# A change to a kernel

A Trainium2 kernel in raw Bass. Each change is traced through the code before it is run; then its result is given, and at the end why.

## The inputs

From the reference program:

~~~python
D_MODEL = 1024
BATCH = 1
SEQ = 512
DEPTH = 2
N_MIX_HEADS = 16
HEAD_DIM = D_MODEL // N_MIX_HEADS
N_HEADS_DIL = 6
DILATED_PAIRS = ((128, 1), (512, 4), (2048, 16))
N_HEADS_DIFF = 4
DIFF_QK_DIM = HEAD_DIM // 2
N_HEADS_SB = 6
D_MIX = (N_HEADS_DIL + N_HEADS_DIFF + N_HEADS_SB) * HEAD_DIM
IN_SIZES = (N_HEADS_DIL * HEAD_DIM,) * 3 + (N_HEADS_DIFF * 2 * DIFF_QK_DIM,) * 2 + (N_HEADS_DIFF * HEAD_DIM,) + (N_HEADS_SB * HEAD_DIM,) * 3
D_IN = sum(IN_SIZES)
D_FF = 2816
Q_BLOCK = 128
NORM_EPS = 1e-6
N_NORMS = 6
D_MIX_2 = D_MODEL
HG_WIDTH = D_MIX_2 // 2
HG_HEAD_DIM = 128
HG_HEADS = HG_WIDTH // HG_HEAD_DIM
HG_CHUNK = 64
NSA_WIDTH = D_MIX_2 - HG_WIDTH
NSA_HEAD_DIM = 64
NSA_HEADS = NSA_WIDTH // NSA_HEAD_DIM
NSA_KV_GROUPS = 2
NSA_HPG = NSA_HEADS // NSA_KV_GROUPS
CMP_BLOCK = 32
CMP_STRIDE = 16
CMP_HIDDEN = 128
SLC_BLOCK = 64
SLC_TOPK = 16
SLC_LOCAL = 2
WINDOW = 512
Q_BLOCK_2 = 64
N_BUCKETS = 32
MAX_DISTANCE = 128
ALPHA = (2.0 * DEPTH) ** 0.25
def setup_inputs(seed=0):
    out = dict(first_inputs(seed))
    for name, value in second_inputs(seed + 1).items():
        if name != "x":
            out[name + "_2"] = value
    return out
def setup_inputs(seed=0):
    import zlib
    import numpy as np
    out = dict(_drawn_inputs(seed))
    spreads = {}
    factors = {'diff_subln_gain': 3.321,
     'hg_lb_param_2': 4.544,
     'hg_norm_w_2': 8.0,
     'cmp_pos_k_2': 64.0,
     'cmp_pos_v_2': 47.011,
     'rel_bias_2': 8.0}
    for name, (base, spread) in spreads.items():
        noise = np.random.default_rng([zlib.crc32(name.encode()), seed]).standard_normal(out[name].shape)
        drawn = base * np.exp(spread * noise) if base else spread * noise
        out[name] = __import__('jax').numpy.asarray(drawn.astype(out[name].dtype))
    for name, factor in factors.items():
        out[name] = (out[name] * factor).astype(out[name].dtype)
    return out
~~~

## The kernel

This version passes the check below. Parts that the changes do not touch are left out, as marked.

~~~python
from contextlib import ExitStack
import math
import numpy as np
import concourse.bass as bass
from concourse import mybir
F32 = mybir.dt.float32
F32R = mybir.dt.float32r
BF16 = mybir.dt.bfloat16
ALU = mybir.AluOpType
ACT = mybir.ActivationFunctionType
AX_X = mybir.AxisListType.X
P = 128
S = 512
NT = S // P
D = 1024
KD = D // P
FF = 2816
KF = FF // P
DEPTH = 2
NSLOT = 2
WIDE = KD * P
# ... lines 22 to 28 left out
DIL, DIFF, SB = 6, 4, 6
DH = 64
QA, KA, QB, KB, QC, KC = 0, 3, 6, 8, 10, 13
HG = 4
NSA = 8
LEVELS = 7
CMP_END = 31
NCMP = 31
# ... lines 37 to 41 left out
    def take(self, n):
        a = self.at
        self.at += n
        assert self.at <= self.width, (self.at, self.width)
        return self.tensor[:, a:self.at]
def triangle(a):
    return [0, 512, 896, 1152][a]
def build(nc, t):
    ctx = ExitStack()
    with ctx:
        def sb(name, shape, dt=F32):
            return ctx.enter_context(nc.sbuf_tensor(name, shape, dt))
        bank = [ctx.enter_context(nc.psum_tensor(f"bank{i}", [P, 512], F32)) for i in range(8)]
# ... lines 55 to 70 left out
        M = 27136
# ... lines 72 to 74 left out
        MW = ((nc.sbuf_usable_end - base) // 4 - M - S) // 16 * 16
        acc = at("acc", M + MW, [P, S])[:, :]
        mix = at("mix", M, [P, MW])
        projT = mix[:, 0:16 * S].rearrange("p (c s) -> p c s", c=16)
        nsem = {}
# ... lines 80 to 82 left out
        slot_in = [sem(f"slot_in{i}") for i in range(NSLOT)]
        w_hi = sem("w_hi")
        w_lo = sem("w_lo")
        slots_done = sem("slots_done")
        xsq_ready = sem("xsq_ready")
# ... lines 88 to 91 left out
        h_hi = sem("h_hi")
        gsteps = sem("gsteps")
        o_hi = sem("o_hi")
        tab_in = sem("tab_in")
        g_free = sem("g_free")
        silu_ready = sem("silu_ready")
        sq_ready = sem("sq_ready")
        sq_used = sem("sq_used")
# ... lines 100 to 103 left out
        h_ready = sem("h_ready")
        par_in = sem("par_in")
        par_ready = sem("par_ready")
        seq = sem("seq")
        io = sem("io")
        r_steps = sem("r_steps")
        tp_free = sem("tp_free")
        vp_free = sem("vp_free")
        s_ready = sem("s_ready")
        p_max = sem("p_max")
        p_exp = sem("p_exp")
        p_rec = sem("p_rec")
        p_norm = sem("p_norm")
# ... lines 117 to 132 left out
        y_done = sem("y_done")
        c_ready = sem("c_ready")
        w_in1 = sem("w_in1")
# ... lines 136 to 138 left out
        c_out = sem("c_out")
        c_done = sem("c_done")
# ... lines 141 to 164 left out
        sc = Layout(work, 3072)
        sq = sc.take(2 * S).rearrange("p (b s) -> p b s", b=2)
# ... lines 167 to 172 left out
        OFF, ONES, BLK, NEGL, IDENT, SUF, MASK = 0, 1, 2, 3, 4, 5, 6
        onesD, blk64, negL, ident, negones = (mats[:, i, :] for i in (ONES, BLK, NEGL, IDENT, OFF))
        def slot_sem(eng, n, i=0, per=0):
            eng.wait_ge(slot_in[n % NSLOT], i * (16 * per // NSLOT) + 16 * (n // NSLOT + 1))
        def landed(eng, n, i=0, per=0):
# ... lines 178 to 183 left out
        def load(eng, n, src, width, i=0, per=0):
# ... lines 185 to 187 left out
        def stream(eng, layer, arr, first, count, n0, width):
            def src(k):
                return arr[bass.ds(layer, 1), bass.ds(k, 1), :, 0:width].rearrange("a b p n -> (a b p) n")
            head = max(0, NSLOT - n0)
            for k in range(head):
                load(eng, n0 + k, src(first + k), width)
            loops = (count - head) // NSLOT
            if loops:
                with eng.Fori(0, loops) as i:
                    for k in range(head, head + NSLOT):
                        load(eng, n0 + k, src(i * NSLOT + (first + k)), width, i, NSLOT)
            for k in range(head + loops * NSLOT, count):
                load(eng, n0 + k, src(first + k), width)
# ... lines 201 to 206 left out
        def hi(eng, n, width=WIDE, i=0, per=0):
# ... lines 208 to 213 left out
        def lo(eng, n, width=WIDE, i=0, per=0):
# ... lines 215 to 221 left out
        def width(n):
            return widths[n] if n < len(widths) else WIDE
# ... lines 224 to 226 left out
        def add_squares(eng, r, m, i=0, per=0):
            eng.wait_ge(sq_ready, i * per + (8 * r + m + 1))
            if m == 0:
                eng.tensor_copy(acc, sq[:, 0, :]).then_inc(sq_used, 1)
# ... lines 231 to 242 stand in the diff
        def pe_stat_out(eng, r):
            eng.wait_ge(sq_used, 8 * r + 8 + 2)
            eng.matmul(bank[6][:, :], onesD, acc, start=True, stop=True).then_inc(stat_ready, 1)
        def pe_stat_in(eng, p, columns=False):
# ... lines 247 to 252 left out
        def act_root(eng, q, eps, on=6):
# ... lines 254 to 282 left out
        def dve_post(eng, q, n, g, h0=None, gains=None):
# ... lines 284 to 293 left out
        def pair_of(eng, n, out0, out1, h0):
            landed(eng, n + 1)
            for kc in range(KD):
                eng.wait_ge(h_ready, h0 + kc + 1)
                for u, out in enumerate((out0, out1)):
                    mm = product(eng, out, n + u, kc * P, (kc + 1) * P, hH[:, kc, :], hL[:, kc, :],
# ... lines 300 to 302 left out
        def pe_ffn(eng, c, n0, h0, free, stat=None):
            def slot(i, k, u):
                n = n0 + 2 * k + u
                landed(eng, n, i, 4)
                for kc in range(KD):
                    mm = product(eng, bank[k + 2 * u][:, :], n, kc * P, (kc + 1) * P,
# ... lines 309 to 322 left out
            n1 = n0 + 2 * KF
            def down(m, i=0, per=0, first=False):
                free(eng, m, i, per)
                kc = 0
                for s, tiles_ in enumerate(DOWN):
                    n = n1 + 3 * m + s
                    landed(eng, n, i, 3 * per)
                    for b in range(tiles_):
                        if first and kc in (0, KF - 2, KF - 1):
                            eng.wait_ge(g_free, KF * (c + 1) + 2 - (2, 1, 0)[(0, KF - 2, KF - 1).index(kc)])
                        mm = product(eng, bank[4 + m % 2][:, :], n, b * P, (b + 1) * P,
                                     guH[:, kc, :], guL[:, kc, :], kc == 0, kc == KF - 1)
                        kc += 1
                    mm.then_inc(slots_done, 1)
            down(0, first=True)
            down(1)
            with eng.Fori(0, 3) as i:
                down(2, i, 2)
                down(3, i, 2)
        def rms_free(q):
# ... lines 343 to 359 stand in the diff
                    eng.wait_ge(g_free, i * 2 + (KF * c + k + 1))
                    eng.wait_ge(slots_done, i * 4 + (n0 + 2 * k + 1))
# ... lines 362 to 366 left out
            if stat is not None:
# ... lines 368 to 410 left out
        def dve_ffn(eng, c, n0, scaled):
            steps = 3 if scaled else 2
            with eng.Fori(0, KF // 2) as i:
                for k in range(2):
# ... lines 415 to 427 left out
                    eng.tensor_tensor(full, tmp[:, k, :], up, ALU.mult).then_inc(gsteps, 1)
                    eng.wait_ge(gsteps, i * (2 * steps) + (g + 1))
                    eng.tensor_copy(at_h, full).then_inc(gsteps, 1)
                    eng.wait_ge(gsteps, i * (2 * steps) + (g + 2))
                    eng.tensor_tensor(at_l, full, at_h, ALU.subtract).then_inc(g_free, 1)
# ... lines 433 to 439 stand in the diff
                pair_of(eng, n0, bank[0][:, :], bank[1][:, :], h0)
                j = a + 2
            for j in range(j, z):
                if j >= banks:
                    eng.wait_ge(tp_free, j - banks + 1)
                n = n0 + j - a
                landed(eng, n)
                for kc in range(KD):
                    mm = product(eng, bank[j % banks][:, :], n, kc * P, (kc + 1) * P,
# ... lines 449 to 457 left out
        def act_proj_T(eng, n0, a, z, place, scale, forget):
            for j in range(a, z):
                n = n0 + j - a
                eng.wait_ge(slots_done, n + 1)
                p = place(j)
                eng.activation(projT[:, p, :], bank[j % 2][:, :], ACT.Copy, scale=scale(p)).then_inc(tp_free, 1)
                hi(eng, n + 2, width(n + 2))
                if forget:
                    act_forget(eng, j - a)
# ... lines 467 to 473 stand in the diff
                landed(eng, n)
                for k in range(count):
# ... lines 476 to 481 stand in the diff
                        mm = eng.matmul(out, y, a, start=False, stop=(kc == KD - 1))
                    kc += 1
                mm.then_inc(slots_done, 1)
        def dve_proj_N(eng, n0, banks, dst, w=512, slots=4, scale=None):
            eng.wait_ge(slots_done, n0 + slots)
            for b in range(NT):
                if scale is None:
                    eng.tensor_copy(dst[:, b, :], bank[banks[b]][:, 0:w]).then_inc(vp_free, 1)
                else:
                    eng.tensor_scalar(dst[:, b, :], bank[banks[b]][:, 0:w], scale[:, b:b + 1], None,
                                      ALU.mult).then_inc(vp_free, 1)
        V1 = yT[:, :, :].rearrange("p c s -> p (c s)").rearrange("p (b n) -> p b n", b=NT)
        sc = Layout(mix, MW)
# ... lines 495 to 506 stand in the diff
        lamcol, negcol = small[:, 96:97], small[:, 97:98]
        subg = small[:, 98:99]
# ... lines 509 to 511 left out
        units = [(h, i) for h in range(DIL + DIFF) for i in range(NT)]
        maps = []
        for u, (h, i) in enumerate(units):
            maps += [(u, 0)] + ([(u, 1)] if h >= DIL else [])
        first_map = [next(k for k, (v, _) in enumerate(maps) if v == u) for u in range(len(units))]
        def operands(h, w):
            if h < DIL:
                lo = (h % 2) * DH
                return QA + h // 2, KA + h // 2, lo, lo + DH
            g = h - DIL
            lo = (g % 2) * DH + w * 32
# ... lines 523 to 529 stand in the diff
                q, kk, lo, hi = operands(h, w)
                if k >= 3:
                    eng.wait_ge(p_max, k - 2)
                eng.matmul(bank[k % 3][:, 0:(i + 1) * P], projT[lo:hi, q, i * P:(i + 1) * P],
# ... lines 534 to 545 stand in the diff
                eng.wait_ge(p_back, NT * (h + 1))
                if h % 2 == 0 and pair >= 2:
                    eng.wait_ge(o_taken, pair - 1)
                lo = (h % 2) * DH
                for j in range(NT):
                    mm = eng.matmul(bank[5 + 2 * (pair % 2)][lo:lo + DH, j * P:S],
                                    V1[:, j, h * DH:(h + 1) * DH], probT[:, h % 2, j, j * P:S],
# ... lines 553 to 559 stand in the diff
                        scores(k)
                        k += 1
                if 0 <= u - LAG < len(units):
                    turn(u - LAG)
                v = u - LAG - 1
                if v >= 0 and v % NT == NT - 1:
                    pv(v // NT)
                    if v // NT == DIL + 1 or v // NT == DIL + 3:
                        pair = v // NT // 2
                        eng.wait_ge(d_sq, pair - 2)
                        eng.matmul(bank[6][:, :], blk64, dsq, start=True, stop=True).then_inc(d_sum, 1)
# ... lines 571 to 603 stand in the diff
                if pair < DIL // 2:
                    eng.wait_ge(o_hi, pair + 1)
                    eng.tensor_tensor(hL[:, pair, :], b, hH[:, pair, :], ALU.subtract).then_inc(o_taken, 1)
                else:
# ... lines 608 to 623 stand in the diff
                if 1 <= u <= len(units):
                    post(u - 1)
        def act_soft(eng):
            def back(u):
                h, i = units[u]
                eng.wait_ge(p_turn, u + 1)
                if h >= 2 and i == 0:
                    eng.wait_ge(o_ready, h - 1)
                eng.activation(probT[:, h % 2, 0:i + 1, i * P:(i + 1) * P],
                               bank[3 + u % 2][:, 0:(i + 1) * P].rearrange("p (j s) -> p j s", j=i + 1),
                               ACT.Copy).then_inc(p_back, 1)
            def take(pair):
                eng.wait_ge(o_ready, 2 * pair + 2)
                b = bank[5 + 2 * (pair % 2)][:, :]
                if pair < DIL // 2:
                    eng.activation(hH[:, pair, :], b, ACT.Copy).then_inc(o_hi, 1)
                    return
                n = pair - DIL // 2
                eng.activation(dsq, b, ACT.Square).then_inc(d_sq, 1)
                eng.wait_ge(d_sum, n + 1)
                if n:
                    eng.wait_ge(o_taken, DIL // 2 + n)
                eng.activation(lnv, bank[6][:, :], ACT.Ln, bias=EPS_RMS).then_inc(d_rs, 1)
# ... lines 647 to 666 stand in the diff
                eng.wait_ge(o_taken, m + 1)
# ... lines 668 to 674 left out
        def pe_stick(eng):
            eng.wait_ge(p_back, len(units))
            eng.wait_ge(o_taken, 5)
            def z(h):
# ... lines 679 to 681 left out
                for a in (0, 1, 3, 2):
                    c0, c1 = zcols(a, a * P, S)
                    eng.matmul(zb(h, a)[:, c0:c1], projT[lo:lo + DH, kk, a * P:(a + 1) * P],
                               projT[lo:lo + DH, q, a * P:S], start=(a != 3), stop=False,
                               skip_group_check=True)
                    mm = eng.matmul(zb(h, a)[:, c0:c0 + P], matsb[:, 0, :], matsb[:, 1, :],
                                    start=False, stop=True, skip_group_check=True)
                mm.then_inc(z_ready, 1)
            def cum(h):
                eng.wait_ge(z_sp, 4 * (h + 1))
                for a in (0, 1, 3, 2):
                    for b in range(a, NT):
                        c0, c1 = zcols(a, b * P, S)
                        mm = eng.matmul(zb(h, a)[:, c0:c1], negL if a == b else negones,
# ... lines 696 to 698 left out
            def pv(h):
# ... lines 700 to 703 left out
                for a in range(NT):
                    mm = eng.matmul(bank[7][lo:lo + DH, a * P:S], V1[:, a, 640 + h * DH:640 + (h + 1) * DH],
# ... lines 706 to 718 left out
            def take(pair):
                eng.wait_ge(o_hi, DIL // 2 + pair + 1)
                eng.tensor_tensor(hL[:, 5 + pair, :], bank[7][:, :], hH[:, 5 + pair, :],
                                  ALU.subtract).then_inc(o_taken, 1)
# ... lines 723 to 756 left out
            def take(pair):
                eng.wait_ge(z_pv, 2 * pair + 2)
                eng.activation(hH[:, 5 + pair, :], bank[7][:, :], ACT.Copy).then_inc(o_hi, 1)
# ... lines 760 to 767 left out
        def pe_out(eng, n0, free):
            def col(m):
                free(eng, m)
                landed(eng, n0 + m)
                for kc in range(KD):
                    mm = product(eng, bank[4 + m % 2][:, :], n0 + m, kc * P, (kc + 1) * P,
                                 hH[:, kc, :], hL[:, kc, :], kc == 0, kc == KD - 1)
# ... lines 775 to 786 stand in the diff
                sp.dma_start(gnext, t["gfirst"]).then_inc(io, 16)
                sp.dma_start(xT[:, :, :], t["xT"]).then_inc(io, 16)
# ... lines 789 to 794 stand in the diff
                act.wait_ge(io, 32)
                act_split(act, None, gnext, True)
                hi(act, 0)
                hi(act, 1)
            @block.vector
# ... lines 800 to 805 stand in the diff
            @block.gpsimd
# ... lines 807 to 815 stand in the diff
        n_out = n_in + N_IN
        n_ffn1 = n_out + KD
        total_slots[0] = n_ffn1 + FFN_SLOTS + 2
        def of_layer(layer, name):
            return t[name][bass.ds(layer, 1), :, :].rearrange("a p n -> (a p) n")
        with nc.Fori(0, DEPTH) as layer:
            with nc.Block() as block:
                @block.sync
                def _(sp):
                    sp.dma_start(small[:, 0:48], of_layer(layer, "gains1")).then_inc(par_in, 16)
                    sp.dma_start(small[:, 98:100], of_layer(layer, "subg")).then_inc(par_in, 16)
                    sp.dma_start(lam_in[:, 0:129], of_layer(layer, "lam")).then_inc(par_in, 16)
# ... lines 828 to 836 stand in the diff
                @block.tensor
                def _(pe):
                    pe_ffn(pe, 0, n_ffn0, 0, rms_free(0), stat=0)
                    pe_stat_out(pe, 0)
# ... lines 841 to 848 stand in the diff
                    pe.wait_ge(d_out, 4)
                    pe_out(pe, n_out, rms_free(1))
                    pe_stat_out(pe, 1)
                    pe_ffn(pe, 1, n_ffn1, 16, rms_free(2), stat=2)
                    pe_stat_out(pe, 2)
                @block.scalar
                def _(act):
                    act_ffn(act, 0, 0, n_ffn0, 0)
                    act.wait_ge(par_in, 64)
                    act_split(act, 0, gcol[:, 16:24], True)
                    act_hi(act, n_in + 2, 2)
                    act_root(act, 2, EPS_RMS)
                    act.activation(rlog, bank[7][:, 0:NT], ACT.Ln, bias=EPS_RMS).then_inc(r_steps, 1)
                    act.wait_ge(r_steps, 1)
                    act.activation(rcol, rlog, ACT.Exp, scale=-0.5).then_inc(r_steps, 1)
                    act_hi(act, n_in + 4, 22)
                    act.wait_ge(seq, 4)
                    act.activation(lamtmp[:, 2:4], lamtmp[:, 0:2], ACT.Exp).then_inc(par_ready, 1)
                    act_soft(act)
                    act_stick(act)
                    for m in range(KD):
                        act_y(act, 1, n_out, 1, m)
                        hi(act, n_out + m + 2)
                    act_root(act, 3, EPS_RMS)
                    act_split(act, 8, gcol[:, 32:40], True)
                    act_ffn(act, 1, 2, n_ffn1, 4)
# ... lines 875 to 882 stand in the diff
                    dve.tensor_tensor(lamprod, lam_in[:, 0:64].rearrange("p (a n) -> p a n", a=2),
                                      lam_in[:, 64:128].rearrange("p (a n) -> p a n", a=2), ALU.mult).then_inc(seq, 1)
                    dve.wait_ge(seq, 2)
                    dve.tensor_reduce(lamtmp[:, 0:2], lamprod, AX_X, ALU.add).then_inc(seq, 1)
                    dve.tensor_scalar(subg, subg, small[:, 99:100], None, ALU.mult).then_inc(seq, 1)
# ... lines 888 to 894 stand in the diff
                    dve_proj_T(dve, n_in, [-DH ** -0.5] * 3 + [1.0] * 3 + [-32 ** -0.5] * 2 + [1.0] * 2
                               + [DH ** -0.5] * 3 + [1.0] * 3)
                    dve.wait_ge(r_steps, 2)
                    dve_proj_N(dve, n_in + 16, V_BANKS[0], V1[:, :, 0:512], scale=rcol)
                    dve_proj_N(dve, n_in + 20, V_BANKS[1], V1[:, :, 512:1024], scale=rcol)
# ... lines 900 to 902 left out
                    dve.tensor_scalar(negcol, lamtmp[:, 4:5], lam_in[:, 128:129], None, ALU.subtract).then_inc(seq, 1)
                    dve.wait_ge(seq, 6)
                    dve.wait_ge(tab_in, 16)
# ... lines 906 to 917 stand in the diff
                    pool_ffn(pool, n_ffn0)
                    pool_post(pool, 0)
                    los(pool, n_in + 2, n_out + 2)
                    pool_diff(pool)
                    los(pool, n_out + 2, n_ffn1 + 2)
                    pool_post(pool, 8)
# ... lines 924 to 932 stand in the diff
        sc.take(16 * S)
        forget_at = sc.at
        LF = sc.take(2048).rearrange("p (b n) -> p b n", b=NT)
        HV = sc.take(2048).rearrange("p (b n) -> p b n", b=NT)
        tab2 = mix[:, forget_at:forget_at + NSA * S].rearrange("p (h s) -> p h s", h=NSA)
# ... lines 938 to 955 left out
        sc.at = both_at
# ... lines 957 to 963 left out
        ST = sc.take(512).rearrange("p (r s) -> p r s", r=4)
# ... lines 965 to 969 left out
        QI = yflat[:, 3584:4096].rearrange("p (r s) -> p r s", r=4)
# ... lines 971 to 1251 left out
        sc.at = both_at
        p3 = [sc.take(3 * S).rearrange("p (w s) -> p w s", w=3) for _ in range(2)]
        p3.append(mix[:, 0:3 * S].rearrange("p (w s) -> p w s", w=3))
        diag = mix[:, 3 * S:3 * S + 6 * P].rearrange("p (r w s) -> p r w s", r=2, w=3)
# ... lines 1256 to 1363 left out
        def act_nsa(eng):
            def back(u):
                h, i = divmod(u, NT)
                if i == 0 and h >= 2:
                    eng.wait_ge(o_ready, h - 1)
                for w in range(3):
                    eng.wait_ge(p_turn, 3 * u + w + 1)
                    if w == 0:
                        eng.activation(probC[0:cw(i), h % 2, i * P:(i + 1) * P], bank[6][0:cw(i), 0:P],
                                       ACT.Copy).then_inc(p_back, 1)
                    else:
                        eng.activation(pT[h % 2][:, w - 1, 0:i + 1, i * P:(i + 1) * P],
                                       bank[2 + w][:, 0:(i + 1) * P].rearrange("p (j s) -> p j s", j=i + 1),
                                       ACT.Copy).then_inc(p_back, 1)
            for u in range(NU + 2):
                if u < NU:
                    i = u % NT
                    for w in range(3):
# ... lines 1382 to 1384 left out
                        eng.activation(p3[u % 3][:, w, 0:m], p3[u % 3][:, w, 0:m], ACT.Exp, scale=-1.0,
                                       bias=st3[:, a:a + 1], accum_out=st3[:, 16 + a:17 + a]).then_inc(p_exp, 1)
# ... lines 1387 to 1392 left out
        def dve_sum(eng, q, n1, per_tile, m, i=0, per=0):
# ... lines 1394 to 1399 left out
        def add_output(eng, q, m, i=0, per=0):
# ... lines 1401 to 1407 left out
        def pe_layer_norm(eng, q):
            eng.wait_ge(acc_steps, 8 * q + 8)
            eng.matmul(bank[6][:, :], onesD, acc, start=True, stop=True).then_inc(stat_ready, 1)
            for m in range(KD):
                eng.wait_ge(sq_ready, 8 * q + m + 1)
                eng.matmul(bank[7][:, :], onesD, sq[:, m % 2, :], start=(m == 0), stop=(m == KD - 1),
                           skip_group_check=True).then_inc(sq_used, 1)
        def dve_ln(eng, q, g, h0=None):
# ... lines 1416 to 1419 left out
        def pool_ln(eng, q, b):
            for m in range(KD):
                eng.wait_ge(t_ready, 8 * q + m + 1)
                eng.tensor_scalar(xT[:, m, :], tmp[:, m % 2, :], b[:, m:m + 1], None, ALU.add).then_inc(x_ready, 1)
        def act_ln(eng, q):
            for m in range(KD):
                eng.wait_ge(c_ready, 8 * q + m + 1)
# ... lines 1427 to 1483 stand in the diff
        total_slots[0] = n_ffn2 + FFN_SLOTS + 2
        widths += [WIDE] * n_vg + [c * VG for c in VG_ROWS]
        with nc.Fori(0, DEPTH) as layer:
            with nc.Block() as block:
                @block.sync
                def _(sp):
                    sp.dma_start(par, of_layer(layer, "par2")).then_inc(par_in, 16)
                    sp.dma_start(small[:, 0:32], of_layer(layer, "ln2")).then_inc(par_in, 16)
                    sp.dma_start(flags, of_layer(layer, "flags")).then_inc(par_in, 16)
                    sp.dma_start(T2[:, 2:4, :], of_layer(layer, "lbp")).then_inc(par_in, 16)
                    sp.dma_start(mix[:, forget_at + 4096:forget_at + 6144], t["table2"]).then_inc(par_in, 16)
                    sp.dma_start(valid, t["valid"]).then_inc(par_in, 16)
                    stream(sp, layer, t["w8_2"], 2, 2, n_in2 + 2, WIDE)
                    sp.dma_start(w1k, of_layer(layer, "w1k")).then_inc(w_in1, 16)
                    stream(sp, layer, t["w8_2"], 4, 1, n_in2 + 4, WIDE)
                    sp.dma_start(w1v, of_layer(layer, "w1v")).then_inc(w_in1, 16)
                    stream(sp, layer, t["w8_2"], 5, 19, n_in2 + 5, WIDE)
                    for k, c in enumerate(VG_ROWS):
                        load(sp, n_vg + k, t["vg_2"][bass.ds(layer, 1), k, :, 0:c * VG].rearrange("a p n -> (a p) n"), c * VG)
                    stream(sp, layer, t["w8_2"], 24, 2, n_out2, WIDE)
                    sp.wait_ge(ho_ready, HU)
                    sp.dma_start(tab2, t["bias"]).then_inc(tab_in, 16)
                    stream(sp, layer, t["w8_2"], 26, KD - 2 + A, n_out2 + 2, WIDE)
                    stream_down(sp, layer, t["down_2"], 0, n_ffn2 + A)
                    stream(sp, layer, t["next_2"], 0, 2, n_ffn2 + A + B, WIDE)
                @block.tensor
                def _(pe):
# ... lines 1511 to 1532 left out
                def _(act):
# ... lines 1534 to 1536 left out
                    def scale(p):
# ... lines 1538 to 1557 left out
                    act_down(act, n_ffn2 + A, lambda m, i, per: None)
                    act_ln(act, 1)
# ... lines 1560 to 1568 stand in the diff
                    dve_compress(dve)
# ... lines 1570 to 1590 left out
                @block.gpsimd
                def _(pool):
                    los(pool, 2, n_out2 + 2)
                    pool_hgrn(pool)
                    los(pool, n_out2 + 2, n_ffn2 + 2)
                    pool_ln(pool, 0, b1)
# ... lines 1597 to 1605 stand in the diff
                sp.dma_start(t["out"], xT[:, :, :]).then_inc(io, 16)
                sp.wait_ge(io, 16)
def alibi(n):
    return 2.0 ** (-8.0 * np.arange(1, n + 1, dtype=np.float32) / np.float32(n))
def constants():
# ... lines 1611 to 1614 left out
    mult = np.where((dist >= 0) & (count > 0), count, 1)
# ... lines 1616 to 1682 left out
def constants_2():
    x = np.arange(640)
    dist = S - 1 - x
    onehot = np.zeros((33, 640), np.float32)
    seen = dist >= 0
    onehot[bucket(dist)[seen], x[seen]] = -1.0
# ... lines 1689 to 1713 left out
        hq, hf, hi, hg, nq, kc, vc, ks, vs, kw, vw, gt = (w_in_2[l][:, c[i]:c[i + 1]] for i in range(12))
        turned = np.concatenate([hq, hg, nq[:, order]], 1)
# ... lines 1716 to 1739 left out
    t["spread"] = nc.dram_tensor("spread", (NSA, 640), F32).ap()
    t["bias"] = nc.dram_tensor("bias", (P, NSA, S), F32).ap()
# ... lines 1742 to 1746 left out
~~~

## The check

Each version is built for the chip and then run in the instruction-level simulator with its race detector on. The run must end, and the outputs must be finite and agree with the reference within bounds. A version can fail by a data race, a semaphore race, a deadlock, NaN or inf, wrong values, a read of memory that it has not written, or a refusal by the build. The simulator fills memory that was never written with NaN and refuses most reads of bytes that still belong to an earlier tile.

## Change 1, to the kernel above

~~~diff
--- before.py
+++ after.py
@@ -231,12 +231,6 @@
                 return
             eng.wait_ge(sq_used, i * per + (8 * r + m + 2))
             eng.tensor_tensor(acc, acc, sq[:, m % 2, :], ALU.add).then_inc(sq_used, 1)
-        def add_all_squares(eng, r):
-            add_squares(eng, r, 0)
-            with eng.Fori(0, 3) as i:
-                for m in (1, 2):
-                    add_squares(eng, r, m, i, 2)
-            add_squares(eng, r, KD - 1)
         def sum_x_squares(eng, p):
             eng.wait_ge(xsq_ready, 8 * p + 8)
             eng.tensor_reduce(acc, yT[:, :, :].rearrange("p c s -> p s c"), AX_X, ALU.add).then_inc(xsq_summed, 1)
@@ -343,17 +337,27 @@
             def wait(eng, m, i=0, per=0):
                 if 8 * q + m >= 2:
                     eng.wait_ge(sq_ready, i * per + (8 * q + m - 1))
+                    eng.wait_ge(y_done, i * per + (8 * q + m + 1))
             return wait
         def ln_free(q):
             def wait(eng, m, i=0, per=0):
                 eng.wait_ge(y_done, i * per + (8 * q + m + 1))
             return wait
-        def act_y(eng, q, n1, per_tile, m, i=0, per=0):
+        def act_y(eng, r, n1, per_tile, m, i=0, per=0):
+            eng.wait_ge(slots_done, i * (per * per_tile) + (n1 + per_tile * (m + 1)))
+            eng.wait_ge(sq_used, i * per + (8 * r + m + 1))
+            eng.activation(sq[:, m % 2, :], bank[4 + m % 2][:, :], ACT.Square).then_inc(sq_ready, 1)
+        def dve_y(eng, r, n1, per_tile, m, i=0, per=0):
             eng.wait_ge(slots_done, i * (per * per_tile) + (n1 + per_tile * (m + 1)))
             dst = yT[:, m, :] if per == 0 else yT[:, bass.ds(i * per + m, 1), :].rearrange("p a s -> p (a s)")
-            eng.activation(dst, bank[4 + m % 2][:, :], ACT.Copy)
-            eng.wait_ge(sq_used, i * per + (8 * q + m + 1))
-            eng.activation(sq[:, m % 2, :], bank[4 + m % 2][:, :], ACT.Square).then_inc(sq_ready, 1)
+            eng.tensor_copy(dst, bank[4 + m % 2][:, :]).then_inc(y_done, 1)
+            add_squares(eng, r, m, i, per)
+        def dve_ys(eng, r, n1):
+            dve_y(eng, r, n1, 3, 0)
+            with eng.Fori(0, 3) as i:
+                for m in (1, 2):
+                    dve_y(eng, r, n1, 3, m, i, 2)
+            dve_y(eng, r, n1, 3, KD - 1)
         def act_silu(eng, c, n0, stat=None):
             def silu(k, i=0):
                 if stat is None:
@@ -433,7 +437,7 @@
         gcol = small[:, 0:48]
         ghalf = small[:, 48:96]
         N_IN = 24
-        V_BANKS = ((3, 4, 5, 6), (7, 0, 1, 2))
+        V_BANKS = ((3, 4, 5, 6), (7, 3, 4, 5))
         def pe_proj_T(eng, n0, a, z, banks, h0=None, stat=None):
             j = a
             if h0 is not None:
@@ -467,7 +471,7 @@
         def act_hi(eng, n0, slots):
             for n in range(n0, n0 + slots):
                 hi(eng, n, width(n))
-        def pe_proj_N(eng, n0, banks, w=512, per=(2, 2, 2, 2)):
+        def pe_proj_N(eng, n0, banks, w=512, per=(2, 2, 2, 2), taken=None):
             kc = 0
             for s, count in enumerate(per):
                 n = n0 + s
@@ -476,6 +480,8 @@
                     a, b = (v[:, n % NSLOT, k * w:(k + 1) * w] for v in (wH, wL))
                     for tile in range(NT):
                         out = bank[banks[tile]][:, 0:w]
+                        if taken and kc == 0:
+                            eng.wait_ge(vp_free, taken[tile])
                         x, y = (v[:, kc, tile * P:(tile + 1) * P] for v in (hH, hL))
                         eng.matmul(out, x, a, start=(kc == 0), stop=False)
                         eng.matmul(out, x, b, start=False, stop=False)
@@ -495,12 +501,15 @@
         sc.take(16 * S)
         tab1_at = sc.at
         tab1 = sc.take(10 * S).rearrange("p (h s) -> p h s", h=10)
-        PR = 4
-        prob = sc.take(PR * S).rearrange("p (b s) -> p b s", b=PR)
+        PR = 8
+        prob = [sc.take(S) for _ in range(PR // 2)]
         probT = sc.take(4 * S * 2).rearrange("p (b j s) -> p b j s", b=2, j=NT)
         stat = sc.take(64)
         absz = sc.take(1280)
-        softp = sc.take(2560).rearrange("p (r n) -> p r n", r=2)
+        softp = sc.take(2560)
+        prob += [softp[:, i * S:(i + 1) * S] for i in range(PR - PR // 2)]
+        diag = absz[:, 0:PR * P].rearrange("p (r n) -> p r n", r=PR)
+        softp = softp.rearrange("p (r n) -> p r n", r=2)
         wts = probT.rearrange("p b j s -> p b (j s)")
         dsq = sc.take(S)
         dfull = sc.take(2 * S).rearrange("p (n s) -> p n s", n=2)
@@ -523,7 +532,6 @@
             return QB + g // 2, KB + g // 2, lo, lo + 32
         def pe_soft(eng):
             eng.wait_ge(tp_free, 16)
-            eng.wait_ge(vp_free, 8)
             def scores(k):
                 u, w = maps[k]
                 h, i = units[u]
@@ -534,12 +542,17 @@
                            projT[lo:hi, kk, 0:(i + 1) * P], start=True, stop=True).then_inc(s_ready, 1)
             def turn(u):
                 h, i = units[u]
-                eng.wait_ge(p_norm, u + 1)
+                ks = [k for k, (v, _) in enumerate(maps) if v == u]
+                eng.wait_ge(p_norm, ks[-1] + 1)
+                if u == 0:
+                    eng.wait_ge(vp_free, 8)
                 if u >= 2:
                     eng.wait_ge(p_back, u - 1)
                 for j in range(i + 1):
-                    mm = eng.transpose(bank[3 + u % 2][:, j * P:(j + 1) * P],
-                                       prob[:, first_map[u] % PR, j * P:(j + 1) * P], ident)
+                    for k in ks:
+                        mm = eng.matmul(bank[3 + u % 2][:, j * P:(j + 1) * P], prob[k % PR][:, j * P:(j + 1) * P],
+                                        diag[:, k % PR, :], start=(k == ks[0]), stop=(k == ks[-1]),
+                                        skip_group_check=True)
                 mm.then_inc(p_turn, 1)
             def pv(h):
                 pair = h // 2
@@ -553,7 +566,7 @@
                                     start=(j == 0), stop=(j == NT - 1), skip_group_check=True)
                 mm.then_inc(o_ready, 1)
             k = 0
-            LAG = 2
+            LAG = 3
             for u in range(len(units) + LAG + 1):
                 if u < len(units):
                     while k < len(maps) and maps[k][0] == u:
@@ -571,33 +584,19 @@
         def dve_soft(eng):
             def post(u):
                 h, i = units[u]
-                w = (i + 1) * P
-                k = first_map[u]
-                if h < DIL:
+                for k, (v, which) in enumerate(maps):
+                    if v != u:
+                        continue
+                    c = k % PR
                     eng.wait_ge(p_exp, k + 1)
-                    eng.reciprocal(stat[:, 32 + k % PR:33 + k % PR], stat[:, 16 + k % PR:17 + k % PR]).then_inc(p_rec, 1)
-                    rec[0] += 1
-                    eng.wait_ge(p_rec, rec[0])
-                    a = prob[:, k % PR, 0:w]
-                    eng.tensor_scalar(a, a, stat[:, 32 + k % PR:33 + k % PR], None, ALU.mult).then_inc(p_norm, 1)
-                    return
-                a, b = k % PR, (k + 1) % PR
-                eng.wait_ge(p_exp, k + 2)
-                eng.reciprocal(stat[:, 32 + a:33 + a], stat[:, 16 + a:17 + a]).then_inc(p_rec, 1)
-                eng.reciprocal(stat[:, 32 + b:33 + b], stat[:, 16 + b:17 + b]).then_inc(p_rec, 1)
-                rec[0] += 2
-                eng.wait_ge(p_rec, rec[0])
-                eng.tensor_scalar(prob[:, a, 0:w], prob[:, a, 0:w], stat[:, 32 + a:33 + a], None, ALU.mult).then_inc(p_rec, 1)
-                eng.tensor_scalar(stat[:, 48 + b:49 + b], stat[:, 32 + b:33 + b], negcol, None, ALU.mult).then_inc(p_rec, 1)
-                rec[0] += 2
-                eng.wait_ge(p_rec, rec[0])
-                eng.scalar_tensor_tensor(prob[:, a, 0:w], prob[:, b, 0:w], stat[:, 48 + b:49 + b],
-                                         prob[:, a, 0:w], ALU.mult, ALU.add).then_inc(p_norm, 1)
+                    eng.reciprocal(stat[:, 32 + c:33 + c], stat[:, 16 + c:17 + c]).then_inc(p_rec, 1)
+                    eng.wait_ge(p_rec, k + 1)
+                    eng.tensor_scalar(diag[:, c, :], ident, stat[:, 32 + c:33 + c], negcol if which else None,
+                                      ALU.mult, *([ALU.mult] if which else [])).then_inc(p_norm, 1)
             def freed(k):
                 if k >= PR:
                     v = maps[k - PR][0]
                     eng.wait_ge(p_turn, v + 1)
-            rec = [0]
             k = 0
             def take(pair):
                 b = bank[5 + 2 * (pair % 2)][:, :]
@@ -608,16 +607,16 @@
                     n = pair - DIL // 2
                     eng.wait_ge(d_rs, 2 * n + 2)
                     eng.scalar_tensor_tensor(dfull[:, n, :], b, subg, rs, ALU.mult, ALU.mult).then_inc(o_taken, 1)
-            for u in range(len(units) + 4):
-                if u >= 4 and (u - 4) % (2 * NT) == 2 * NT - 1:
-                    take((u - 4) // (2 * NT))
+            for u in range(len(units) + 5):
+                if u >= 5 and (u - 5) % (2 * NT) == 2 * NT - 1:
+                    take((u - 5) // (2 * NT))
                 if u < len(units):
                     while k < len(maps) and maps[k][0] == u:
                         h, i = units[u]
                         w = (i + 1) * P
                         eng.wait_ge(s_ready, k + 1)
                         freed(k)
-                        eng.tensor_tensor_reduce(prob[:, k % PR, 0:w], bank[k % 3][:, 0:w],
+                        eng.tensor_tensor_reduce(prob[k % PR][:, 0:w], bank[k % 3][:, 0:w],
                                                  tab1[:, h, S - w:S], 1.0, 3.0e38, ALU.add, ALU.min,
                                                  stat[:, k % PR:k % PR + 1]).then_inc(p_max, 1)
                         k += 1
@@ -647,20 +646,20 @@
                 eng.wait_ge(d_rs, 2 * n + 1)
                 eng.activation(rs, lnv, ACT.Exp, scale=-0.5).then_inc(d_rs, 1)
             k = 0
-            for u in range(len(units) + 3):
+            for u in range(len(units) + 4):
                 if u < len(units):
                     while k < len(maps) and maps[k][0] == u:
                         h, i = units[u]
                         w = (i + 1) * P
                         eng.wait_ge(p_max, k + 1)
-                        eng.activation(prob[:, k % PR, 0:w], prob[:, k % PR, 0:w], ACT.Exp, scale=-1.0,
+                        eng.activation(prob[k % PR][:, 0:w], prob[k % PR][:, 0:w], ACT.Exp, scale=-1.0,
                                        bias=stat[:, k % PR:k % PR + 1],
                                        accum_out=stat[:, 16 + k % PR:17 + k % PR]).then_inc(p_exp, 1)
                         k += 1
-                if 0 <= u - 2 < len(units):
-                    back(u - 2)
-                if u >= 3 and (u - 3) % (2 * NT) == 2 * NT - 1:
-                    take((u - 3) // (2 * NT))
+                if 0 <= u - 3 < len(units):
+                    back(u - 3)
+                if u >= 4 and (u - 4) % (2 * NT) == 2 * NT - 1:
+                    take((u - 4) // (2 * NT))
         def pool_diff(eng):
             for n in range(2):
                 m = DIL // 2 + n
@@ -775,12 +774,30 @@
                 mm.then_inc(slots_done, 1)
             for m in range(KD):
                 col(m)
-        def start_layer(eng):
-            for s in nsem.values():
-                eng.sem_clear(s)
-            for s, n in ((slot_in[0], 16), (slot_in[1], 16), (w_hi, 2), (w_lo, 2), (h_hi, KD),
-                         (h_ready, KD), (xsq_ready, KD)):
-                eng.sem_inc(s, n)
+        found = {"slot_in0": 16, "slot_in1": 16, "w_hi": 2, "w_lo": 2, "h_hi": KD, "h_ready": KD,
+                 "xsq_ready": KD, "g_free": 2, "sq_used": 2, "y_done": 2}
+        def start_layer(block):
+            names = list(nsem)
+            def clear(eng, quarter):
+                for name in names[quarter::4]:
+                    eng.sem_clear(nsem[name])
+                for name in names[quarter::4]:
+                    if name in found:
+                        eng.sem_inc(nsem[name], found[name])
+            @block.sync
+            def _(sp):
+                clear(sp, 0)
+            @block.scalar
+            def _(act):
+                clear(act, 1)
+            @block.vector
+            def _(dve):
+                clear(dve, 2)
+            @block.gpsimd
+            def _(pool):
+                clear(pool, 3)
+        onehot, rb, rows8, flip = mix[0:33, 0:640], mix[0:33, 640:648], mix[0:8, 648:1288], mix[:, 1288:1288 + P]
+        turned, biases = (mix[:, a:a + NSA * S].rearrange("p (h s) -> p h s", h=NSA) for a in (1536, 1536 + NSA * S))
         with nc.Block() as block:
             @block.sync
             def _(sp):
@@ -789,6 +806,28 @@
                 for n in range(2):
                     load(sp, n, t["first"][n, :, :], WIDE)
                 sp.dma_start(mats[:, :, :], t["mats"]).then_inc(par_in, 16)
+                sp.dma_start(onehot, t["onehot"]).then_inc(tab_in, 16)
+                sp.dma_start(rb[0:32, :], t["rel_bias"]).then_inc(tab_in, 16)
+                sp.dma_start(rb[32:33, :], t["one8"]).then_inc(tab_in, 16)
+                sp.dma_start(flip, t["flip"]).then_inc(tab_in, 16)
+                sp.wait_ge(c_done, 2)
+                sp.dma_start(t["spread"], rows8).then_inc(w_in1, 16)
+                sp.wait_ge(w_in1, 16)
+                sp.dma_start(turned, bass.AP(tensor=t["spread"].tensor, offset=0,
+                                             ap=[[1, P], [640, NSA], [1, S]])).then_inc(w_in1, 16)
+                sp.wait_ge(c_done, 2 + NSA)
+                sp.dma_start(t["bias"], biases).then_inc(w_in1, 16)
+                sp.wait_ge(w_in1, 48)
+            @block.tensor
+            def _(pe):
+                pe.wait_ge(tab_in, 64)
+                for n, c in enumerate((0, 320)):
+                    pe.matmul(bank[n][0:8, 0:320], rb, onehot[:, c:c + 320], start=True, stop=True).then_inc(c_out, 1)
+                pe.wait_ge(w_in1, 32)
+                for h in range(NSA):
+                    pe.matmul(bank[2 + h % 2][:, :], flip, turned[:, h, :], start=True, stop=True).then_inc(c_out, 1)
+                    if h < NSA - 1:
+                        pe.wait_ge(c_done, 2 + h)
             @block.scalar
             def _(act):
                 act.preload_act_table_set(EXP_LN)
@@ -800,6 +839,12 @@
             def _(dve):
                 for m in range(KD):
                     rest(dve, 0, m, gnext)
+                for n, c in enumerate((0, 320)):
+                    dve.wait_ge(c_out, n + 1)
+                    dve.tensor_copy(rows8[:, c:c + 320], bank[n][0:8, 0:320]).then_inc(c_done, 1)
+                for h in range(NSA):
+                    dve.wait_ge(c_out, 2 + h + 1)
+                    dve.tensor_copy(biases[:, h, :], bank[2 + h % 2][:, :]).then_inc(c_done, 1)
                 dve.wait_ge(par_in, 16)
                 dve.tensor_copy(matsb[:, 0, :], ident)
                 dve.tensor_copy(matsb[:, 1, :], mats[:, MASK, :])
@@ -807,9 +852,7 @@
             def _(pool):
                 los(pool, 0, 2)
         with nc.Block() as block:
-            @block.sync
-            def _(sp):
-                start_layer(sp)
+            start_layer(block)
         FFN_SLOTS = 2 * KF + 3 * KD
         A, B = 2 * KF, 3 * KD
         n_ffn0, n_in = 0, FFN_SLOTS
@@ -828,9 +871,10 @@
                     sp.dma_start(gnext, of_layer(layer, "gnext")).then_inc(par_in, 16)
                     stream(sp, layer, t["w8_1"], 2, A - 2, n_ffn0 + 2, WIDE)
                     stream_down(sp, layer, t["down_1"], 0, n_ffn0 + A)
+                    stream(sp, layer, t["w8_1"], A, 4, n_in, WIDE)
                     sp.wait_ge(slots_done, n_in)
                     sp.dma_start(tab1, t["table1"]).then_inc(tab_in, 16)
-                    stream(sp, layer, t["w8_1"], A, N_IN + KD, n_in, WIDE)
+                    stream(sp, layer, t["w8_1"], A + 4, N_IN + KD - 4, n_in + 4, WIDE)
                     stream(sp, layer, t["w8_1"], A + N_IN + KD, A, n_ffn1, WIDE)
                     stream_down(sp, layer, t["down_1"], B, n_ffn1 + A)
                     stream(sp, layer, t["next_1"], 0, 2, n_ffn1 + A + B, WIDE)
@@ -841,8 +885,7 @@
                     pe_proj_T(pe, n_in, 0, 16, 3, h0=8, stat=1)
                     pe.wait_ge(r_steps, 1)
                     pe_proj_N(pe, n_in + 16, V_BANKS[0])
-                    pe.wait_ge(tp_free, 16)
-                    pe_proj_N(pe, n_in + 20, V_BANKS[1])
+                    pe_proj_N(pe, n_in + 20, V_BANKS[1], taken=(1, 1, 2, 3))
                     pe_soft(pe)
                     pe_stick(pe)
                     pe.wait_ge(o_taken, 8)
@@ -875,8 +918,6 @@
                     act_split(act, 16, gnext, True)
                 @block.vector
                 def _(dve):
-                    dve.sem_inc(g_free, 2)
-                    dve.sem_inc(sq_used, 2)
                     sum_x_squares(dve, 0)
                     dve.wait_ge(par_in, 64)
                     dve.tensor_scalar(ghalf, gcol, 0.5, None, ALU.mult).then_inc(seq, 1)
@@ -888,7 +929,7 @@
                     dve.wait_ge(seq, 4)
                     dve.wait_ge(rs_ready, 1)
                     dve_ffn(dve, 0, n_ffn0, True)
-                    add_all_squares(dve, 0)
+                    dve_ys(dve, 0, n_ffn0 + A)
                     dve_post(dve, 1, 0, ghalf[:, 8:16], 8, gcol[:, 16:24])
                     sum_x_squares(dve, 1)
                     dve.wait_ge(rs_ready, 3)
@@ -906,12 +947,12 @@
                     dve_soft(dve)
                     dve_stick(dve)
                     for m in range(KD):
-                        add_squares(dve, 1, m)
+                        dve_y(dve, 1, n_out, 1, m)
                     dve_post(dve, 3, 8, gcol[:, 24:32], 16, gcol[:, 32:40])
                     sum_x_squares(dve, 2)
                     dve.wait_ge(rs_ready, 5)
                     dve_ffn(dve, 1, n_ffn1, True)
-                    add_all_squares(dve, 2)
+                    dve_ys(dve, 2, n_ffn1 + A)
                     dve_post(dve, 5, 16, ghalf[:, 40:48], 24, gnext)
                 @block.gpsimd
                 def _(pool):
@@ -924,9 +965,7 @@
                     pool_ffn(pool, n_ffn1)
                     pool_post(pool, 16)
             with nc.Block() as block:
-                @block.sync
-                def _(sp):
-                    start_layer(sp)
+                start_layer(block)
         HQ, HGT, NQ, KCM, VCM, KSL, KWI = 0, 4, 8, 12, 13, 14, 15
         yflat = yT[:, :, :].rearrange("p c s -> p (c s)")
         sc = Layout(mix, MW)
@@ -1427,57 +1466,6 @@
                 eng.wait_ge(sq_used, 8 * q + m + 1)
                 eng.activation(sq[:, m % 2, :], yT[:, m, :], ACT.Square).then_inc(sq_ready, 1)
             act_root(eng, q, EPS_LN, 7)
-        with nc.Block() as block:
-            @block.sync
-            def _(sp):
-                for s in nsem.values():
-                    sp.sem_clear(s)
-        with nc.Block() as block:
-            a0 = 64
-            onehot = mix[0:33, a0:a0 + 640]
-            rb = mix[0:33, a0 + 640:a0 + 648]
-            rows8 = mix[0:8, a0 + 648:a0 + 1288]
-            flip = mix[:, a0 + 1288:a0 + 1288 + P]
-            turned = mix[:, a0 + 1500:a0 + 1500 + NSA * S].rearrange("p (h s) -> p h s", h=NSA)
-            @block.sync
-            def _(sp):
-                sp.dma_start(onehot, t["onehot"]).then_inc(io, 16)
-                sp.dma_start(rb[0:32, :], t["rel_bias"]).then_inc(io, 16)
-                sp.dma_start(rb[32:33, :], t["one8"]).then_inc(io, 16)
-                sp.dma_start(flip, t["flip"]).then_inc(io, 16)
-                sp.wait_ge(c_done, 2)
-                sp.dma_start(t["spread"], rows8).then_inc(w_in1, 16)
-                sp.wait_ge(w_in1, 16)
-                sp.dma_start(turned, bass.AP(tensor=t["spread"].tensor, offset=0,
-                                             ap=[[1, P], [640, NSA], [1, S]])).then_inc(par_in, 16)
-                sp.wait_ge(par_in, 16)
-                sp.wait_ge(c_done, 2 + NSA)
-                sp.dma_start(t["bias"], tab2).then_inc(par_in, 16)
-                sp.wait_ge(par_in, 32)
-            @block.tensor
-            def _(pe):
-                pe.wait_ge(io, 64)
-                for n, c in enumerate((0, 320)):
-                    pe.matmul(bank[n][0:8, 0:320], rb, onehot[:, c:c + 320], start=True, stop=True).then_inc(c_out, 1)
-                pe.wait_ge(par_in, 16)
-                for h in range(NSA):
-                    if h == 0:
-                        pe.wait_ge(c_done, 2)
-                    if h >= 2:
-                        pe.wait_ge(c_done, 2 + h - 1)
-                    pe.matmul(bank[h % 2][:, :], flip, turned[:, h, :], start=True, stop=True).then_inc(c_out, 1)
-            @block.vector
-            def _(dve):
-                for n, c in enumerate((0, 320)):
-                    dve.wait_ge(c_out, n + 1)
-                    dve.tensor_copy(rows8[:, c:c + 320], bank[n][0:8, 0:320]).then_inc(c_done, 1)
-                for h in range(NSA):
-                    dve.wait_ge(c_out, 2 + h + 1)
-                    dve.tensor_copy(tab2[:, h, :], bank[h % 2][:, :]).then_inc(c_done, 1)
-        with nc.Block() as block:
-            @block.sync
-            def _(sp):
-                start_layer(sp)
         n_in2, n_vg = 0, 24
         n_out2 = n_vg + len(VG_ROWS)
         n_ffn2 = n_out2 + KD
@@ -1560,9 +1548,6 @@
                     act_split(act, 8, None, False)
                 @block.vector
                 def _(dve):
-                    dve.sem_inc(g_free, 2)
-                    dve.sem_inc(sq_used, 2)
-                    dve.sem_inc(y_done, 2)
                     dve.wait_ge(par_in, 96)
                     dve_windows(dve)
                     dve_proj_N(dve, n_in2 + 4, (2, 3, 4, 5), LF)
@@ -1597,9 +1582,7 @@
                     pool_ffn(pool, n_ffn2)
                     pool_ln(pool, 1, b2)
             with nc.Block() as block:
-                @block.sync
-                def _(sp):
-                    start_layer(sp)
+                start_layer(block)
         with nc.Block() as block:
             @block.sync
             def _(sp):
~~~

### Trace

1. The diff in order:
   - `add_all_squares` is removed.
   - `rms_free` gains a `y_done` wait.
   - `act_y` keeps only the Square. `dve_y`/`dve_ys` copy banks 4/5 to `yT`, then add squares.
   - `V_BANKS[1]` becomes (7,3,4,5), with `taken=(1,1,2,3)`.
   - `PR` goes to 8: `prob[4..7]` lie in `softp`, and `diag` lies in `absz`.
   - `turn` uses matmuls against `diag`. `post` issues one reciprocal and one diagonal per map. `LAG` is 3, and the ACT and DVE lags each grow by one.
   - `start_layer` is split over four engines, with initial counts in `found`.
   - The bias table moves into the first block: `mix`, banks 0 to 3, `tab_in`, `w_in1`, `c_out`, `c_done`.
   - Four weight slots load before `tab1`. The DVE `sem_inc` lines and the middle blocks go.

2. Is bank 4+m%2 overwritten before the DVE copy? `y_done` starts at 2. For q=0, m=2 PE waits `y_done >= 3`, which is copy 0. For m=7 it waits 8, which is six copies, m=5 included. For q=1, m=0 it waits 9, and r=0 leaves 10. In the loop, i=2 with m=1 gives `dve_y` a wait of n1+12+6 = n1+18 and destination index 5, the sixth tile. Tiles 0, 1..6 and 7 are each covered once. Closed.

3. Does anything wait for the last `yT` copies? `add_squares` follows each copy on the same queue. `pe_stat_out` waits `sq_used >= 8r+10`, so it follows the final add. The Trainium skill's PSUM page calls the VectorE queue strict FIFO, and the statistic returns to DVE through PE and ACT before the post step. For r=1 the old V1 reads of `yT` precede `pe_out` on PE, and `slots_done >= n_out+1` gates the first overwrite. Closed, apart from the unseen body of `dve_post`.

4. May ACT Square and DVE copy read bank 4 together? For m=0 both wait only on `slots_done`, since `sq_used >= 8r+1` is already met. Nothing orders the two reads. The Trainium skill's PSUM page says that two engines on one bank and quadrant collide on silicon, reads included. No bytes are written by either reader, so there is no memory-value race. Whether the simulator's detector counts a pair of reads is not in the code. This stays as the main risk.

5. Second V projection: `dve_proj_N` frees banks 3,4,5,6 at `vp_free` 1,2,3,4. New tiles 1,2,3 target 3,4,5 and wait 1,2,3. Tile 0 takes bank 7, whose only earlier reader is `rlog`, before `r_steps >= 1`. Scores take banks 0..2 after `tp_free >= 16`. `turn(0)` waits `vp_free >= 8` before bank 3, and later `pv` calls on banks 5 and 7 follow it on PE. The first `dve_proj_N` waits n_in+20 slots, which PE reaches before the `taken` waits. Closed.

6. Ring storage: `prob[4..7]` need 2048 columns of 2560, and `diag` needs 8*128 = 1024 of 1280. `stat` indices reach 39 of 64. Does map k=8 overwrite live data? `freed(8)` waits `p_turn >= 1`, and `diag[:,0]` is rewritten later on that same DVE queue. For a DIFF unit, k-8 belongs to u-4 or an earlier unit, whose turn PE issues by iteration u-1, before scores(u). Closed in both directions.

7. Arithmetic of `turn`: lhsT is prob[q, key] and rhs is diag[q, q'], so the output is prob[q',key]/sum[q']. The second map starts False and carries `negcol`, giving the difference. Each j group finishes before the next start, so clearing the bank's bits harms nothing. `diag` is fp32 SBUF with two fp32 pointer scalars. `negcol` is awaited by `seq >= 6` before `dve_soft`. `p_rec` now advances once per map, matching k+1. `p_norm` is awaited at ks[-1]+1: 1 for u=0, 26 for u=24, 56 for u=39.

8. Does the new lag lock? There are 40 units. PE runs 44 iterations and v reaches 39 at u=43. ACT runs 44, its last take being at 43. DVE runs 45, its last take being at 44. At p=3, PE iteration 35 turns unit 32, then does pv(7), which needs `p_back >= 32`; ACT reached that at iteration 34. ACT takes at 35, PE's `d_sum` follows, and DVE takes at 36. `pv(8)` at PE iteration 39 needs `o_taken >= 3`, done by DVE at iteration 28. No cycle.

9. Aliases on leaving soft: ACT's take(4) waits `o_ready >= 10`, after every PE read of `prob` and `diag`. DVE's take(4) waits `d_rs >= 4`, downstream of that. Reuse of `softp` and `absz` by stick is ordered on those engines.

10. `start_layer`: each engine clears one quarter and adds counts only for its own names, so clear precedes increment per semaphore. The block boundaries separate waits from clears. The removed DVE increments of `g_free`, `sq_used` and `y_done` are each replaced by 2. `io` is cleared before the output DMA waits 16.

11. Bias prologue: `tab_in` 64 is four whole loads. `c_done` 2 precedes the spread store, `w_in1` 16 precedes its skewed read, and 32 precedes the flip matmuls. Matmul h=2 on bank 2 follows `c_done >= 3`, which is copy h=0; h=7 follows 8, which is copy h=5. `turned` is 1536..5632 and `biases` 5632..9728, disjoint. The final store is itself waited for at 48, and all names are then cleared.

12. Early stream: n_in..n_in+3 are four slots in two loop trips. They depend on conversions of n_in and n_in+1 at most, which precede `los(pool, n_in + 2, ...)`; none needs `tab1`. The remainder starts at A+4 with 28 slots, so indices join.

13. Weighing: deadlock, ring reuse and arithmetic close. The riskiest new access is DVE's copy of bank 4+m%2. Its overwrite is closed by `y_done >= 8q+m+1`; its overlap with ACT's Square is a pair of reads that the check may or may not reject. The forecast leans to a pass, with a bank conflict as the leading alternative.

Verdict before the run: it passes the check (chance of passing: 66 in 100).

### Result

The version failed with a data race.

~~~text
PsumBankConflict: PSUM bank conflict (core 0): Activation READ(bank4) and the earlier DVE READ(bank4) both use PSUM bank 4, partitions 0-31, and nothing orders them: the earlier instruction is DVE instruction #136 and engine Activation is only synchronized with DVE instructions through #135.
Prior Instruction I-4097 : DVE TensorCopy wait:S[slots_done]>=47 out=[dt.float32@yT_50_set:[[4096, 128], [1, 512]]] in=[dt.float32@bank4_set:[[512, 128], [1, 512]]]  update:S[y_done]++1
Current Instruction I-3274 : ACT Activation wait:S[sq_used]>=R[Activation_tmp_3271] out=[dt.float32@work_56_set:[[3072, 128], [1, 512]]] in=[dt.float32@bank4_set:[[512, 128], [1, 512]], 0, 1, 0] func=ActivationFunctionType.Square  update:S[sq_ready]++1
~~~

## Trying a fix

Step 4 already found this fault. DVE instruction #136 is the `tensor_copy` in `dve_y`; ACT is synchronized only through #135 when its Square reads bank4, since neither read waits for the other. `act_y` must wait for that copy's `y_done` increment.

~~~diff
--- before.py
+++ after.py
@@ -347,4 +347,5 @@
             eng.wait_ge(slots_done, i * (per * per_tile) + (n1 + per_tile * (m + 1)))
             eng.wait_ge(sq_used, i * per + (8 * r + m + 1))
+            eng.wait_ge(y_done, i * per + (8 * r + m + 3))
             eng.activation(sq[:, m % 2, :], bank[4 + m % 2][:, :], ACT.Square).then_inc(sq_ready, 1)
         def dve_y(eng, r, n1, per_tile, m, i=0, per=0):
~~~

`y_done` starts at 2, so copy m of round r brings it to 8r+m+3, the count now awaited. In the other direction, `add_squares` makes DVE wait for Square m before copy m+1, so the bank's reads alternate. No cycle forms: copy m needs only PE's product and earlier Squares. The remaining risks are a left-out caller of `act_y` without a matching `dve_y`, and a second fault hidden in the new soft or V code. Chance of passing: 82 in 100.

The patched version passed the check.

The pass confirms that the `y_done` wait in `act_y` orders the two reads of banks 4 and 5, and that no second fault hid behind the first in the check; the patched version was not run on a chip. It cures the fault. It gives up any overlap of copy m with Square m, which the bank forbids anyway. A `sq_ready` wait placed before the copy in `dve_y` would be another place for the order.

## Why change 1 failed

The deciding rule is that two engines may not touch one PSUM bank and quadrant unordered, reads included. It is in the message and on the Trainium skill's PSUM page, which measured ScalarE reads against VectorE reads: `PSUM_COLLISION`, and mostly wrong data. Before the change both reads stood in `act_y` on ACT alone. On silicon the failing version would risk that error and wrong data whenever the reads overlap.

The trace in hindsight. Step 4 found the exact pair, reasoned correctly that nothing orders it, and cited the page that forbids it. It then wrote "No bytes are written by either reader, so there is no memory-value race", and left open whether the detector counts reads. On that page colliding readers mostly get wrong data though neither writes a byte of the bank, so the forecast should have been a failure.

Step 4 also treated only m=0. `sq_used` starts at 2 and each add raises it by one, so ACT's wait for 8r+m+1 covers the add for m-2 at most and never the copy of the same m. All eight tiles of each r were exposed.

Step 13 ranked a certain lack of order as something the check "may or may not reject". Step 2 rightly closed PE's overwrite, which is a different pair.

To carry over. When a change moves one of two reads of the same PSUM bank and quadrant to another engine, look for a semaphore that orders the two reads with each other, after subtracting its initial count. Ordering the later PE overwrite is not enough, because two reads collide too.
